# A change to a kernel

A Trainium2 kernel in Tile for eight cores. Each change is traced through the code before it is run; then its result is given, and at the end why.

## The inputs

From the reference program:

~~~python
D_MODEL = 1024
BATCH = 1
SEQ = 1024
DEPTH = 2
N_MIXERS = 2
N_LRU_LAYERS = (DEPTH + 1) // 2
N_SB_LAYERS = DEPTH // 2
LRU_HEADS = max(4, D_MODEL // 64)
LRU_BLOCK = max(16, (((4 * D_MODEL) // 3) // LRU_HEADS) // 16 * 16)
LRU_WIDTH = LRU_HEADS * LRU_BLOCK
LRU_C = 8.0
CONV_WIDTH = 4
SB_HEAD_DIM = 64
SB_HEADS = max(4, D_MODEL // SB_HEAD_DIM)
SB_WIDTH = SB_HEADS * SB_HEAD_DIM
Q_BLOCK = 128
RMS_EPS = 1e-6
kernel_name = "hybrid_rglru_stickbreaking_trunk"
_drawn_inputs = setup_float32
def setup_float32(seed: int = 0) -> dict:
    key = jax.random.key(0)
    ks = jax.random.split(key, 12)
    f32 = jnp.float32
    x = jax.random.normal(ks[0], (BATCH, SEQ, D_MODEL), f32)
    norm_g = 1.0 + 0.02 * jax.random.normal(ks[1], (DEPTH, D_MODEL), f32)
    final_norm_g = 1.0 + 0.02 * jax.random.normal(ks[2], (D_MODEL,), f32)
    lru_w_in = jax.random.normal(ks[3], (N_LRU_LAYERS, D_MODEL, 2 * LRU_WIDTH), f32) * D_MODEL ** -0.5
    lru_conv_w = jax.random.normal(ks[4], (N_LRU_LAYERS, CONV_WIDTH, LRU_WIDTH), f32) * CONV_WIDTH ** -0.5
    lru_conv_b = 0.01 * jax.random.normal(ks[5], (N_LRU_LAYERS, LRU_WIDTH), f32)
    lru_w_gates = jax.random.normal(ks[6], (N_LRU_LAYERS, LRU_HEADS, LRU_BLOCK, 2 * LRU_BLOCK), f32) * LRU_BLOCK ** -0.5
    lru_b_gates = 0.01 * jax.random.normal(ks[7], (N_LRU_LAYERS, LRU_HEADS, 2 * LRU_BLOCK), f32)
    u = jax.random.uniform(ks[8], (N_LRU_LAYERS, LRU_WIDTH), f32, minval=0.9, maxval=0.999)
    a0 = u ** (1.0 / LRU_C)
    lru_lambda = jnp.log(a0) - jnp.log1p(-a0)
    lru_w_out = jax.random.normal(ks[9], (N_LRU_LAYERS, LRU_WIDTH, D_MODEL), f32) * LRU_WIDTH ** -0.5
    sb_w_in = jax.random.normal(ks[10], (N_SB_LAYERS, D_MODEL, 4 * SB_WIDTH), f32) * D_MODEL ** -0.5
    sb_w_out = jax.random.normal(ks[11], (N_SB_LAYERS, SB_WIDTH, D_MODEL), f32) * SB_WIDTH ** -0.5
    return {"x": x, "norm_g": norm_g, "final_norm_g": final_norm_g,
            "lru_w_in": lru_w_in, "lru_conv_w": lru_conv_w, "lru_conv_b": lru_conv_b,
            "lru_w_gates": lru_w_gates, "lru_b_gates": lru_b_gates, "lru_lambda": lru_lambda,
            "lru_w_out": lru_w_out, "sb_w_in": sb_w_in, "sb_w_out": sb_w_out}
def setup_float32(seed=0):
    import zlib
    import numpy as np
    out = dict(_drawn_inputs(seed))
    spreads = {}
    factors = {'norm_g': 3.594, 'final_norm_g': 2.784, 'lru_b_gates': 8.0}
    for name, (base, spread) in spreads.items():
        noise = np.random.default_rng([zlib.crc32(name.encode()), seed]).standard_normal(out[name].shape)
        drawn = base * np.exp(spread * noise) if base else spread * noise
        out[name] = __import__('jax').numpy.asarray(drawn.astype(out[name].dtype))
    for name, factor in factors.items():
        out[name] = (out[name] * factor).astype(out[name].dtype)
    return out
def setup_inputs():
    return {k: jnp.asarray(v).astype(jnp.bfloat16) for k, v in setup_float32(0).items()}
~~~

## The kernel

This version passes the check below.

~~~python
from concourse import mybir
import concourse.bass as bass
from concourse.libnrt import (
    TRN2_NUM_CORES_PER_NODE,
    PhysicalAddress,
    get_dma_mask_from_physical,
    logical_to_physical_core_id,
)
BF = mybir.dt.bfloat16
F32 = mybir.dt.float32
AF = mybir.ActivationFunctionType
OP = mybir.AluOpType
GROUPS = [list(range(8))]
ALL = ("core_a", "core_b", "hbm")
EPS = 1e-6
BIG = 30000.0
def input_shard_spec():
    return {
        "lru_conv_w": (None, None, ALL),
        "lru_conv_b": (None, ALL),
        "lru_w_gates": (None, ALL, None, None),
        "lru_b_gates": (None, ALL, None),
        "lru_lambda": (None, ALL),
    }
def kernel(tc, ins, outs):
    nc = tc.nc
    V, S, G, T, SY = nc.vector, nc.scalar, nc.gpsimd, nc.tensor, nc.sync
    out = outs[0][0]
    x = ins["x"][0]
    from contextlib import ExitStack
    es = ExitStack()
    with es:
        wp = es.enter_context(tc.sbuf_pool(name="wp", bufs=1))
        wo1 = wp.tile([128, 10, 1024], BF, name="wo1")
        wo2 = wp.tile([128, 8, 1024], BF, name="wo2")
        sbw = wp.tile([128, 8, 512], BF, name="sbw")
        sbr = sbw
        h2T = [[wp.tile([128, 8, 2, 128], BF, name=f"h2T{f}{i}") for i in range(2)] for f in range(2)]
        rB = [wp.tile([128, 8, 65], F32, name=f"rB{f}") for f in range(2)]
        rbo = [wp.tile([128, 65], F32, name=f"rbo{f}") for f in range(2)]
        vr = [wp.tile([128, 4], F32, name=f"vr{f}") for f in range(2)]
        x2b = [[wp.tile([128, 256], BF, name=f"x2b{f}{i}") for i in range(2)] for f in range(2)]
        h2o = [[wp.tile([128, 2, 128], BF, name=f"h2o{f}{i}") for i in range(2)] for f in range(2)]
        xown = wp.tile([128, 2, 512], BF, name="xown")
        x2 = [wp.tile([128, 512], F32, name=f"x2{f}") for f in range(2)]
        fg = wp.tile([128, 512], BF, name="fg")
        sel2 = wp.tile([128, 128], F32, name="sel2")
        yg = [wp.tile([80, 8, 2, 64], BF, name=f"yg{f}") for f in range(2)]
        og = [wp.tile([128, 8, 64], BF, name=f"og{c}") for c in range(2)]
        ob = [wp.tile([128, 512], BF, name=f"ob{c}") for c in range(2)]
        sq2 = wp.tile([128, 512], BF, name="sq2")
        ident = wp.tile([128, 128], BF, name="ident")
        identf = wp.tile([128, 128], F32, name="identf")
        negtri = wp.tile([128, 128], BF, name="negtri")
        selw = wp.tile([128, 255], BF, name="selw")
        ygr = [wp.tile([128, 5, 2, 64], BF, name=f"ygr{f}") for f in range(2)]
        ogr = [wp.tile([128, 8, 64], BF, name=f"ogr{c}") for c in range(2)]
        kA = wp.tile([128, 2, 1024], BF, name="kA")
        qA = wp.tile([128, 2, 1024], BF, name="qA")
        mhalf = wp.tile([128, 8], F32, name="mhalf")
        stat2 = wp.tile([128, 8], F32, name="stat2")
        prm = wp.tile([128, 28], F32, name="prm")
        prmb = wp.tile([128, 28], BF, name="prmb")
        lru = ExitStack()
        lp = lru.enter_context(tc.sbuf_pool(name="lp", bufs=1))
        psm = lru.enter_context(tc.psum_pool(name="psm", bufs=5))
        pst = lru.enter_context(tc.psum_pool(name="pst", bufs=3))
        xs = [lp.tile([128, 1024], BF, name=f"x{i}") for i in range(8)]
        xT = [lp.tile([128, 8, 512], BF, name=f"xT{i}") for i in range(2)]
        wir = [lp.tile([128, 8, 160], BF, name=f"wir{i}") for i in range(2)]
        wx = lp.tile([128, 8, 2, 128], BF, name="wx")
        wc = lp.tile([128, 8, 128], BF, name="wc")
        rstdB = [lp.tile([128, 512], F32, name=f"rstdB{i}") for i in range(2)]
        xbs = [lp.tile([80, 1040], BF, name=f"xbs{i}") for i in range(2)]
        xc = [lp.tile([96, 1024], BF, name=f"xc{i}") for i in range(2)]
        wg = lp.tile([96, 2, 160], BF, name="wg")
        praw = [lp.tile([n, 128], BF, name=f"praw{i}") for i, n in enumerate((8, 2, 10, 8))]
        L = lp.tile([80, 2], F32, name="L")
        m4L = lp.tile([80, 2], F32, name="m4L")
        p2L = lp.tile([80, 2], F32, name="p2L")
        diag = lp.tile([80, 8, 80], BF, name="diag")
        ssq = [lp.tile([128, 4], F32, name=f"ssq{i}") for i in range(2)]
        rs = [lp.tile([128, 4], F32, name=f"rs{i}") for i in range(2)]
        thg = [lp.tile([80, 512], BF, name=f"thg{h}") for h in range(2)]
        junk = lp.tile([128, 512], BF, name="junk")
        sqj = lp.tile([128, 1024], BF, name="sqj")
        def quad(name, dt):
            return [[lp.tile([80, 512], dt, name=f"{name}{h}{f}") for f in range(2)] for h in range(2)]
        thr, thi, av = quad("thr", F32), quad("thi", BF), quad("av", F32)
        Wv = thr
        sg, p1, qq = quad("sg", BF), quad("p1", BF), quad("qq", BF)
        gs = [[lp.tile([96, 512], BF, name=f"gs{h}{f}") for f in range(2)] for h in range(2)]
        hh, sW = quad("hh", BF), quad("sW", BF)
        def warm(n):
            pw = psm.tile([128, 512], F32, name="pw", tag="m")
            for _ in range(n):
                T.matmul(pw[:], lhsT=junk[:, 0:128], rhs=junk[:], start=True, stop=True)
        ms = ExitStack()
        ms.enter_context(tc.manual_schedule())
        V.memset(ident[:], 1.0)
        V.memset(praw[1][:], 0.0)
        V.memset(praw[2][:], 0.0)
        V.memset(junk[:], 0.0)
        S.dma_start(out=praw[1][0:2, 0:80], in_=ins["lru_lambda"][0].rearrange("(h p) -> h p", p=80))
        S.activation(L[:], junk[0:80, 0:2], AF.Softplus)
        for i in range(4):
            SY.dma_start(out=xs[i][:], in_=x[128 * i:128 * i + 128, :])
        SY.dma_start(out=praw[0][:], in_=ins["norm_g"][0].rearrange("(k p) -> k p", p=128))
        SY.dma_start(out=praw[2][0:8, 0:80], in_=ins["lru_conv_w"][0].rearrange("k (h p) -> (k h) p", p=80))
        SY.dma_start(out=praw[2][8:10, 0:80], in_=ins["lru_conv_b"][0].rearrange("(h p) -> h p", p=80))
        pid = G.partition_id()
        G.affine_select(out=ident[:], in_=ident[:], pattern=[[1, 128]], base=0, channel_multiplier=-1,
                        compare_op=OP.is_equal, fill=0.0)
        def load_wi(p):
            G.dma_start(out=wir[p][:, :, 0:160], in_=ins["lru_w_in"][0][:, bass.ds(pid * 160 + 1280 * p, 160)].rearrange("(k p) c -> p k c", p=128))
        load_wi(0)
        load_wi(1)
        G.memset(mhalf[:], -0.5)
        G.memset(xc[0][64:96], 1.0)
        G.memset(xc[1][64:96], 1.0)
        V.memset(wx[:, :, :, 80:96], 0.0)
        def selects():
            G.memset(negtri[:], -1.0)
            G.affine_select(out=negtri[:], in_=negtri[:], pattern=[[-1, 128]], base=0, channel_multiplier=1,
                            compare_op=OP.is_gt, fill=0.0)
            for h in range(2):
                rows = slice(64 - 64 * h, 96 - 64 * h)
                G.memset(kA[rows, h], -1.0)
                G.affine_select(out=kA[rows, h].rearrange("p (j s) -> p j s", s=128),
                                in_=kA[rows, h].rearrange("p (j s) -> p j s", s=128),
                                pattern=[[-1, 8], [0, 128]], base=0, channel_multiplier=1,
                                compare_op=OP.is_gt, fill=0.0)
        def load_sbw(w):
            G.dma_start(out=sbr[:, :, 128 * w:128 * w + 128],
                        in_=ins["sb_w_in"][0][:, bass.ds(pid * 128 + 1024 * w, 128)].rearrange("(k p) c -> p k c", p=128))
        V.tensor_copy(identf[:], ident[:])
        V.tensor_copy(sel2[:], ident[:])
        V.tensor_copy(sel2[0:64, 64:128], ident[0:64, 0:64])
        V.tensor_copy(sel2[64:128, 0:64], ident[64:128, 64:128])
        V.memset(xbs[0][:, 0:3], 0.0)
        V.memset(xbs[1][:, 0:3], 0.0)
        warm(5)
        def rsqrt(dst, src, n):
            V.tensor_scalar(out=src, in0=src, scalar1=1.0 / 1024.0, scalar2=EPS, op0=OP.mult, op1=OP.add)
            G.tensor_tensor(out=dst, in0=src, in1=mhalf[:, 0:n], op=OP.pow)
        def SQ(i):
            S.activation(sqj[:], xs[i][:], AF.Square, accum_out=ssq[i // 4][:, i % 4:i % 4 + 1])
        def TR(i):
            pt = pst.tile([128, 8, 128], BF, name="pt")
            for k in range(8):
                T.transpose(pt[:, k], xs[i][:, 128 * k:128 * k + 128], ident[:])
            V.tensor_copy(xT[i // 4][:, :, 128 * (i % 4):128 * (i % 4) + 128], pt[:])
        def BC(hf):
            pb = psm.tile([128, 512], F32, name="pb", tag="m")
            for i in range(4):
                T.matmul(pb[:, 128 * i:128 * i + 128], lhsT=rs[hf][:, i:i + 1].to_broadcast([128, 128]),
                         rhs=identf[:], start=True, stop=True)
            V.tensor_copy(rstdB[hf][:], pb[:])
        lhs = {(0, 0): lambda k: wx[:, k, 0, 0:80], (0, 1): lambda k: wx[:, k, 0, 0:112], (1, 0): lambda k: wx[:, k, 1],
               (1, 1): lambda k: wx[:, k, 1, 0:112], (2, 0): lambda k: wc[:, k], (2, 1): lambda k: wc[:, k]}
        rows = {(0, 0): 80, (0, 1): 112, (1, 0): 128, (1, 1): 112, (2, 0): 128, (2, 1): 128}
        def inproj(w, hf, bc=None, ps=None, ks=range(8)):
            if ps is None:
                ps = psm.tile([128, 512], F32, name="ps", tag="m")
            for k in ks:
                T.matmul(ps[0:rows[w, hf]], lhsT=lhs[w, hf](k), rhs=xT[hf][:, k], start=(k == 0), stop=(k == 7))
                if bc is not None and k == 5:
                    BC(bc)
            return ps
        def XBE(ps, h, f):
            V.tensor_tensor(out=xbs[h][:, 3 + 512 * f:3 + 512 * f + 512], in0=ps[0:80], in1=rstdB[f][0:80], op=OP.mult)
        def GX(ps, f, h):
            V.tensor_tensor(out=gs[h][f][64:80], in0=ps[96:112], in1=rstdB[f][96:112], op=OP.mult)
        pcs = {}
        def CONV(h, f, bias=True):
            pc = psm.tile([80, 512], F32, name="pc", tag="m")
            for k in range(4):
                T.matmul(pc[:], lhsT=diag[:, 2 * k + h], rhs=xbs[h][:, 512 * f + k:512 * f + k + 512], start=(k == 0), stop=(k == 3))
            pcs[h, f] = pc
            if bias:
                BIAS(h, f)
        def BIAS(h, f):
            pc = pcs[h, f]
            V.tensor_scalar(out=xc[h][0:80, 512 * f:512 * f + 512], in0=pc[:], scalar1=prm[0:80, 18 + h:19 + h], scalar2=None, op0=OP.add)
        def GATES(h, f):
            t = slice(512 * f, 512 * f + 512)
            pr = psm.tile([80, 512], F32, name="pr", tag="m")
            T.matmul(pr[:], lhsT=wg[0:81, h, 0:80], rhs=xc[h][0:81, t], start=True, stop=True)
            pi = psm.tile([80, 512], F32, name="pi", tag="m")
            T.matmul(pi[:], lhsT=wg[0:81, h, 80:160], rhs=xc[h][0:81, t], start=True, stop=True)
            S.activation(thr[h][f][:], pr[:], AF.Tanh, scale=0.5)
            S.activation(thi[h][f][:], pi[:], AF.Tanh, scale=0.5)
            S.activation(av[h][f][:], thr[h][f][:], AF.Exp, scale=m4L[:, h:h + 1], bias=m4L[:, h:h + 1])
            S.activation(Wv[h][f][:], thr[h][f][:], AF.Tanh, scale=p2L[:, h:h + 1], bias=p2L[:, h:h + 1])
        def P1(h, f):
            t = slice(512 * f, 512 * f + 512)
            G.tensor_scalar(out=thi[h][f][:], in0=thi[h][f][:], scalar1=1.0, scalar2=1.0, op0=OP.mult, op1=OP.add)
            G.tensor_tensor(out=p1[h][f][:], in0=thi[h][f][:], in1=xc[h][0:80, t], op=OP.mult)
        def SQRT(h, f):
            S.activation(sW[h][f][:], Wv[h][f][:], AF.Sqrt, scale=0.25)
        def QQ(h, f):
            V.scalar_tensor_tensor(out=qq[h][f][:], in0=av[h][f][:], scalar=1.0, in1=p1[h][f][:], op0=OP.add, op1=OP.mult)
        def SCAN(h, f):
            V.tensor_tensor(out=qq[h][f][:], in0=sW[h][f][:], in1=qq[h][f][:], op=OP.mult)
            V.tensor_tensor_scan(out=hh[h][f][:], data0=av[h][f][:], data1=qq[h][f][:],
                                 initial=(0.0 if f == 0 else hh[h][0][:, 511:512]), op0=OP.mult, op1=OP.add)
        def GE(pg, h, f):
            r = slice(64 * h, 64 * h + 64)
            V.tensor_tensor(out=gs[h][f][0:64], in0=pg[r], in1=rstdB[f][r], op=OP.mult)
        def TG(h, f):
            if f == 0:
                S.activation(thg[h][:], gs[h][f][0:80], AF.Tanh, scale=0.5)
                G.tensor_scalar(out=thg[h][:], in0=thg[h][:], scalar1=0.5, scalar2=0.5, op0=OP.mult, op1=OP.add)
                G.tensor_tensor(out=sg[h][f][:], in0=thg[h][:], in1=gs[h][f][0:80], op=OP.mult)
            else:
                S.activation(sg[h][f][:], gs[h][f][0:80], AF.Silu)
        def YG(h, f):
            V.tensor_tensor(out=yg[f][:, :, h], in0=hh[h][f][:].rearrange("p (s t) -> p s t", t=64),
                            in1=sg[h][f][:].rearrange("p (s t) -> p s t", t=64), op=OP.mult)
        def foldsb(k):
            V.tensor_scalar(out=sbw[:, k], in0=sbr[:, k], scalar1=prm[:, 20 + k:21 + k], scalar2=None, op0=OP.mult)
        def fold(ks):
            for k in ks:
                V.tensor_scalar(out=wx[:, k, :, 0:80], in0=wir[0][:, k].rearrange("p (h c) -> p h c", h=2), scalar1=prm[:, k:k + 1],
                                scalar2=None, op0=OP.mult)
        def foldg():
            w4 = wir[1][:].rearrange("p k (h c) -> p k h c", h=2)
            for h in range(2):
                V.tensor_tensor(out=wx[:, :, 1 - h, 96:112], in0=w4[:, :, h, 64:80],
                                in1=prmb[:, 0:8].unsqueeze(2).to_broadcast([128, 8, 16]), op=OP.mult)
            V.tensor_copy(wx[:, :, 1, 112:128], wx[:, :, 0, 96:112])
        def foldc():
            w4 = wir[1][:].rearrange("p k (h c) -> p k h c", h=2)
            for k in range(8):
                G.tensor_scalar(out=wc[:, k].rearrange("p (h c) -> p h c", h=2), in0=w4[:, k, :, 0:64], scalar1=prm[:, k:k + 1],
                                scalar2=1.0, op0=OP.mult, op1=OP.mult)
        def small(i, n, lo):
            pp = psm.tile([128, n], BF, name="pp", tag="m")
            T.transpose(pp[:], praw[i][:], ident[0:n, 0:n])
            V.tensor_copy(prm[:, lo:lo + n], pp[:])
            V.tensor_copy(prmb[:, lo:lo + n], pp[:])
        for i in range(4):
            SQ(i)
            if i == 0:
                for m in range(4, 8):
                    SY.dma_start(out=xs[m][:], in_=x[128 * m:128 * m + 128, :])
                SY.dma_start(out=praw[3][:], in_=ins["norm_g"][1].rearrange("(k p) -> k p", p=128))
                SY.dma_start(out=wg[0:80], in_=ins["lru_w_gates"][0].rearrange("h i o -> i h o"))
                SY.dma_start(out=wg[80:81], in_=ins["lru_b_gates"][0].unsqueeze(0))
                for R in range(8):
                    SY.dma_start(out=wo1[16 * R:16 * R + 16],
                                 in_=ins["lru_w_out"][0][R * 160:R * 160 + 160].rearrange("(b a) d -> a b d", a=16))
            TR(i)
            if i == 0:
                small(1, 2, 8)
                S.activation(L[:], prm[0:80, 8:10], AF.Softplus, scale=-1.0)
        small(0, 8, 0)
        warm(1)
        fold(range(5))
        rsqrt(rs[0][:], ssq[0][:], 4)
        fold(range(5, 8))
        for i in range(4, 8):
            SQ(i)
        xh = x.rearrange("(f s) c -> s f c", f=2)
        for n in range(2):
            G.dma_start(out=xown[64 * n:64 * n + 64], in_=xh[bass.ds(pid * 64, 64), :, 512 * n:512 * n + 512])
        for n in range(2):
            SY.dma_start(out=fg[64 * n:64 * n + 64], in_=ins["final_norm_g"][512 * n:512 * n + 512].unsqueeze(0).to_broadcast([64, 512]))
        V.tensor_scalar(out=m4L[:], in0=L[:], scalar1=-4.0, scalar2=None, op0=OP.mult)
        V.tensor_scalar(out=p2L[:], in0=L[:], scalar1=2.0, scalar2=None, op0=OP.mult)
        x00 = inproj(0, 0)
        foldc()
        small(2, 10, 10)
        foldg()
        V.tensor_tensor(out=diag[:], in0=ident[0:80, 0:80].unsqueeze(1).to_broadcast([80, 8, 80]),
                        in1=prmb[0:80, 10:18].unsqueeze(2).to_broadcast([80, 8, 80]), op=OP.mult)
        BC(0)
        XBE(x00, 0, 0)
        x10 = inproj(1, 0)
        CONV(0, 0, False)
        XBE(x10, 1, 0)
        BIAS(0, 0)
        CONV(1, 0)
        load_sbw(0)
        load_sbw(1)
        rsqrt(rs[1][:], ssq[1][:], 4)
        GATES(0, 0)
        P1(0, 0)
        load_sbw(3)
        V.tensor_tensor(out=gs[0][0][64:96], in0=x10[96:128], in1=rstdB[0][96:128], op=OP.mult)
        TR(4)
        GATES(1, 0)
        P1(1, 0)
        gd = psm.tile([128, 512], F32, name="gd", tag="m")
        T.matmul(gd[0:16], lhsT=ident[64:96, 80:96], rhs=gs[0][0][64:96], start=True, stop=True)
        g0 = inproj(2, 0)
        V.tensor_copy(gs[1][0][64:80], gd[0:16])
        TR(5)
        BC(1)
        GE(g0, 0, 0)
        GE(g0, 1, 0)
        TR(6)
        TG(0, 0)
        TG(1, 0)
        TR(7)
        small(3, 8, 20)
        load_sbw(2)
        QQ(0, 0)
        SQRT(0, 0)
        SQRT(1, 0)
        x01 = inproj(0, 1)
        QQ(1, 0)
        SCAN(0, 0)
        YG(0, 0)
        SCAN(1, 0)
        YG(1, 0)
        XBE(x01, 0, 1)
        x11 = inproj(1, 1)
        GX(x01, 1, 1)
        XBE(x11, 1, 1)
        CONV(0, 1)
        GX(x11, 1, 0)
        g1 = inproj(2, 1)
        GATES(0, 1)
        with tc.collective(replica_groups=GROUPS, sems=8,
                           shared_outs=[t[:] for t in (*ygr, *h2T[0], *h2T[1], *rB)]) as cc:
            sA, sH, sR = cc.sems[0:2], cc.sems[2:6], cc.sems[6:8]
            def a2a1(f):
                n = cc.remote_dma_broadcast_einops(ygr[f][:], yg[f][:], remote_sem=sA[f],
                                                   rearrange="R (b a) S h t -> S (R a) b h t", sizes={"a": 16})
                cc.wait_inc(sA[f], n, acquire=[ygr[f][:]])
            def omm(f, i, po):
                for j in range(10):
                    for n in range(2):
                        T.matmul(po[64 * n:64 * n + 64], lhsT=ygr[f][:, j % 5, j // 5],
                                 rhs=wo1[:, j, 512 * n + 256 * i:512 * n + 256 * i + 256], start=(j == 0), stop=(j == 9))
                V.tensor_tensor(out=x2b[f][i][:], in0=po[:], in1=xown[:, f, 256 * i:256 * i + 256], op=OP.add)
            na = {}
            def otr(f, i, pt, eng=S):
                for k in range(2):
                    T.transpose(pt[:, k], x2b[f][i][:, 128 * k:128 * k + 128], ident[:])
                (S.copy if eng is S else V.tensor_copy)(h2o[f][i][:], pt[:])
                na[f, i] = cc.remote_dma_broadcast_einops(h2T[f][i][:], h2o[f][i][:], remote_sem=sH[2 * f + i],
                                                          repeat="R p k t -> S p R k t")
            def ostat(f, po):
                for i in range(2):
                    t = slice(256 * i, 256 * i + 256)
                    V.tensor_tensor(out=x2[f][:, t], in0=po[i][:], in1=xown[:, f, t], op=OP.add)
            def osq(f):
                S.activation(sq2[:], x2[f][:], AF.Square, accum_out=stat2[:, f:f + 1])
            def orstd(f, p1_):
                T.matmul(p1_, lhsT=sel2[:], rhs=stat2[:, f:f + 1], start=True, stop=True)
                V.tensor_scalar(out=stat2[:, f:f + 1], in0=p1_, scalar1=1.0 / 1024.0, scalar2=EPS, op0=OP.mult, op1=OP.add)
                G.tensor_tensor(out=rbo[f][:, 64:65], in0=stat2[:, f:f + 1], in1=mhalf[:, 0:1], op=OP.pow)
            def orB(f, p2_):
                T.matmul(p2_, lhsT=rbo[f][0:64, 64:65].to_broadcast([64, 128]), rhs=identf[0:64, 0:64], start=True, stop=True)
                V.tensor_copy(rbo[f][:, 0:64], p2_)
                n = cc.remote_dma_broadcast_einops(rB[f][:], rbo[f][:], remote_sem=sR[f], repeat="R p t -> S p R t")
                cc.wait_inc(sR[f], n, acquire=[rB[f][:]])
            def hwait(f, i):
                cc.wait_inc(sH[2 * f + i], na[f, i], acquire=[h2T[f][i][:]])
            a2a1(0)
            selects()
            P1(0, 1)
            for k in (0, 1, 4, 5):
                foldsb(k)
            po0 = [psm.tile([128, 256], F32, name="po", tag="m") for _ in range(2)]
            omm(0, 0, po0[0])
            omm(0, 1, po0[1])
            otr(0, 0, pst.tile([128, 2, 128], BF, name="pt2", tag="pt"), V)
            otr(0, 1, pst.tile([128, 2, 128], BF, name="pt2", tag="pt"), V)
            ostat(0, po0)
            osq(0)
            CONV(1, 1)
            pb = psm.tile([128, 512], F32, name="pb0", tag="m")
            orstd(0, pb[:, 0:1])
            GATES(1, 1)
            pb = psm.tile([128, 512], F32, name="pb0", tag="m")
            orB(0, pb[:, 0:64])
            GE(g1, 0, 1)
            GE(g1, 1, 1)
            for k in (2, 3, 6, 7):
                foldsb(k)
            P1(1, 1)
            QQ(0, 1)
            SQRT(0, 1)
            SQRT(1, 1)
            QQ(1, 1)
            TG(0, 1)
            TG(1, 1)
            SCAN(0, 1)
            SCAN(1, 1)
            YG(0, 1)
            YG(1, 1)
            a2a1(1)
            lru.close()
            ap = es.enter_context(tc.sbuf_pool(name="ap", bufs=1))
            ar = es.enter_context(tc.sbuf_pool(name="ar", bufs=6))
            ph = ExitStack()
            pa = es.enter_context(tc.psum_pool(name="pa", bufs=2))
            pz = es.enter_context(tc.psum_pool(name="pz", bufs=2))
            pm = ph.enter_context(tc.psum_pool(name="pm", bufs=2))
            qP = ap.tile([128, 1024], BF, name="qP")
            kP = ap.tile([128, 1024], BF, name="kP")
            vT = ap.tile([128, 8, 128], BF, name="vT")
            sgt = ap.tile([128, 1024], BF, name="sgt")
            gt = ap.tile([128, 1024], BF, name="gt")
            tg = ap.tile([128, 1024], BF, name="tg")
            x3 = [ap.tile([128, 512], F32, name=f"x3{c}") for c in range(2)]
            sr = ap.tile([128, 4], F32, name="sr")
            epst = ap.tile([128, 1], F32, name="epst")
            oall = ap.tile([128, 2, 7, 512], BF, name="oall")
            V.memset(epst[:], EPS)
            def proj(w, c, i, ps):
                for k in range(2):
                    for n in range(2):
                        T.matmul(ps[:], lhsT=sbw[:, 4 * n + 2 * i + k, 128 * w:128 * w + 128], rhs=h2T[c][i][:, :, k, 64 * n:64 * n + 64],
                                 start=(i == 0 and k == 0 and n == 0), stop=(i == 1 and k == 1 and n == 1))
                return ps
            def rBc(c):
                return rB[c][:, :, 0:64]
            def c4(ap_):
                return ap_.rearrange("p (r t) -> p r t", t=64)
            def evq(ps, c):
                V.scalar_tensor_tensor(out=c4(qP[:, 512 * c:512 * c + 512]), in0=c4(ps[:]), scalar=0.125, in1=rBc(c), op0=OP.mult, op1=OP.mult)
            def evk(ps, c):
                V.tensor_tensor(out=c4(kP[:, 512 * c:512 * c + 512]), in0=c4(ps[:]), in1=rBc(c), op=OP.mult)
            def evg(ps, c):
                V.tensor_tensor(out=c4(gt[:, 512 * c:512 * c + 512]), in0=c4(ps[:]), in1=rBc(c), op=OP.mult)
            def pad(c):
                for h in range(2):
                    r = slice(64 * h, 64 * h + 64)
                    t = slice(512 * c, 512 * c + 512)
                    V.tensor_copy(qA[r, h, t], qP[r, t])
                    V.tensor_copy(kA[r, h, t], kP[r, t])
            blist = [(c, j) for c in range(2) for j in range(4 * c + 4)]
            blocks = {}
            def geom(c, j):
                lo = max(128 * j, 512 * c)
                return lo, 512 * (c + 1) - lo
            def phase1(c, j):
                lo, w = geom(c, j)
                z = pz.tile([128, 2, 512], F32, name="z", tag="z")
                for h in range(2):
                    r = slice(64 * h, 64 * h + 64)
                    T.matmul(z[:, h, 0:w], lhsT=kP[r, 128 * j:128 * j + 128], rhs=qP[r, lo:lo + w], start=True, stop=True)
                spf = ap.tile([128, 2, w], F32, name=f"spf{c}_{j}")
                sp = ap.tile([128, 2, w], BF, name=f"sp{c}_{j}")
                S.activation(spf[:], z[:, :, 0:w], AF.Softplus)
                if 128 * j >= 512 * c:
                    G.affine_select(out=sp[:, :, 0:128], in_=spf[:, :, 0:128], pattern=[[0, 2], [1, 128]], base=0,
                                    channel_multiplier=-1, compare_op=OP.is_gt, fill=0.0)
                    G.affine_select(out=spf[:, :, 0:128], in_=spf[:, :, 0:128], pattern=[[0, 2], [1, 128]], base=0,
                                    channel_multiplier=-1, compare_op=OP.is_gt, fill=BIG)
                    if w > 128:
                        V.tensor_copy(sp[:, :, 128:w], spf[:, :, 128:w])
                else:
                    G.tensor_copy(sp[:], spf[:])
                blocks[c, j] = (spf, sp)
            pR = {}
            def rsum(c):
                pR = pa.tile([128, 512], F32, name="pR", tag="av")
                m = 2 * c + 2
                for j in range(m):
                    for g in range(2):
                        for h in range(2):
                            o = 64 - 64 * h + 32 * g
                            i = j + m * g
                            lo, w = geom(c, i)
                            T.matmul(pR[o:o + 32, 512 - w:512], lhsT=selw[:, 127 - i:159 - i], rhs=blocks[c, i][1][:, h],
                                     start=(j == 0), stop=(j == m - 1))
                for h in range(2):
                    o = 64 - 64 * h
                    if c == 0:
                        V.tensor_copy(qA[o:o + 32, h, 0:256], pR[o:o + 32, 0:256])
                        V.tensor_copy(qA[o:o + 64, h, 256:512], pR[o:o + 64, 256:512])
                    else:
                        V.tensor_copy(qA[o:o + 64, h, 512:1024], pR[o:o + 64])
            pv = {}
            def vproj(j):
                c = j // 4
                if j % 4 == 0:
                    pv[c] = pa.tile([128, 4, 128], F32, name="pv", tag="av")
                m = 0
                for i in range(2):
                    for k in range(2):
                        for n in range(2):
                            for o in range(2):
                                T.matmul(pv[c][64 * o:64 * o + 64, j % 4], lhsT=h2T[c][i][:, 2 * (j % 4) + o, k, 64 * n:64 * n + 64],
                                         rhs=sbw[:, 4 * n + 2 * i + k, 256:384], start=(m == 0), stop=(m == 7))
                            m += 1
                if j % 4 == 3:
                    V.tensor_copy(vr[c][0:64], rB[c][0:64, 0::2, 64])
                    V.tensor_copy(vr[c][64:128], rB[c][64:128, 1::2, 64])
                    V.tensor_tensor(out=vT[:, 4 * c:4 * c + 4], in0=pv[c][:], in1=vr[c][:].unsqueeze(2).to_broadcast([128, 4, 128]), op=OP.mult)
            hwait(0, 0)
            hwait(0, 1)
            q0 = pm.tile([128, 512], F32, name="pq", tag="mm")
            k0 = pm.tile([128, 512], F32, name="pq", tag="mm")
            g0 = pa.tile([128, 512], F32, name="pg", tag="av")
            for i in range(2):
                for w, ps in ((0, q0), (1, k0), (3, g0)):
                    proj(w, 0, i, ps)
            evq(q0, 0)
            evk(k0, 0)
            evg(g0, 0)
            V.memset(qA[:], 0.0)
            V.memset(selw[:], 0.0)
            V.memset(selw[:, 127:128], 1.0)
            for h in range(2):
                o = 64 - 64 * h
                V.tensor_copy(kA[o + 32:o + 64, h], kA[o:o + 32, h])
            for j in range(4):
                vproj(j)
            phase1(0, 0)
            phase1(0, 1)
            po1 = [pm.tile([128, 512], F32, name="po1", tag="mm")[:, 0:256] for i in range(2)]
            omm(1, 0, po1[0])
            omm(1, 1, po1[1])
            zt = pa.tile([128, 2, 512], BF, name="pt1", tag="av")
            for i in range(2):
                otr(1, i, zt[:, i, 0:256].rearrange("p (k t) -> p k t", k=2), V)
            ostat(1, po1)
            osq(1)
            pad(0)
            phase1(0, 2)
            phase1(0, 3)
            pb = pa.tile([128, 512], F32, name="pb1", tag="av")
            orstd(1, pb[:, 0:1])
            rsum(0)
            orB(1, pb[:, 64:128])
            hwait(1, 0)
            hwait(1, 1)
            G.dma_start(out=wo2[:], in_=ins["sb_w_out"][0].rearrange("(k p) d -> p k d", p=128))
            V.memset(oall[:], 0.0)
        with tc.collective(replica_groups=GROUPS, sems=5, shared_outs=[t[:] for t in (*ogr, oall)]) as cc:
            sO, sF = cc.sems[0:2], cc.sems[2:5]
            q1 = pm.tile([128, 512], F32, name="pq", tag="mm")
            k1 = pm.tile([128, 512], F32, name="pq", tag="mm")
            for i in range(2):
                for w, ps in ((0, q1), (1, k1)):
                    proj(w, 1, i, ps)
            evq(q1, 1)
            evk(k1, 1)
            vproj(4)
            phase1(1, 0)
            phase1(1, 1)
            vproj(5)
            vproj(6)
            phase1(1, 2)
            phase1(1, 3)
            vproj(7)
            pad(1)
            phase1(1, 4)
            phase1(1, 5)
            g1 = pa.tile([128, 512], F32, name="pg", tag="av")
            for i in range(2):
                proj(3, 1, i, g1)
            evg(g1, 1)
            phase1(1, 6)
            phase1(1, 7)
            pav, zs = {}, []
            def scores(c, j):
                lo, w = geom(c, j)
                spf, sp = blocks[c, j]
                z = (pz, pz, pz3)[len(zs) % 3].tile([128, 2, 512], F32, name="z2", tag="z")
                zs.append(z)
                for h in range(2):
                    T.matmul(z[:, h, 0:w], lhsT=kA[:, h, 128 * j:128 * j + 128], rhs=qA[:, h, lo:lo + w], start=True, stop=False)
                    T.matmul(z[:, h, 0:w], lhsT=negtri[:], rhs=sp[:, h], start=False, stop=True)
                V.tensor_tensor(out=spf[:], in0=z[:, :, 0:w], in1=spf[:], op=OP.subtract)
                att = ar.tile([128, 2, 512], BF, name="att")
                S.activation(att[:, :, 0:w], spf[:], AF.Exp)
                blocks[c, j] = att
            def av_(c, j):
                lo, w = geom(c, j)
                if c not in pav:
                    pav[c] = pa.tile([128, 512], F32, name="pav", tag="av")
                for h in range(2):
                    T.matmul(pav[c][64 * h:64 * h + 64, 512 - w:512], lhsT=vT[:, j, 64 * h:64 * h + 64], rhs=blocks[c, j][:, h, 0:w],
                             start=(j == 0), stop=(j == 4 * c + 3))
            def ogout(c):
                t = slice(512 * c, 512 * c + 512)
                V.tensor_tensor(out=og[c][:].rearrange("p s t -> p (s t)"), in0=pav[c][:], in1=sgt[:, t], op=OP.mult)
                n = cc.remote_dma_broadcast_einops(ogr[c][:], og[c][:], remote_sem=sO[c], rearrange="R p S t -> S p R t")
                cc.wait_inc(sO[c], n, acquire=[ogr[c][:]])
            def gate(c):
                t = slice(512 * c, 512 * c + 512)
                S.activation(tg[:, t], gt[:, t], AF.Tanh, scale=0.5)
                G.tensor_scalar(out=tg[:, t], in0=tg[:, t], scalar1=0.5, scalar2=0.5, op0=OP.mult, op1=OP.add)
                G.tensor_tensor(out=sgt[:, t], in0=tg[:, t], in1=gt[:, t], op=OP.mult)
            ph.close()
            pz3 = es.enter_context(tc.psum_pool(name="pz3", bufs=1))
            order = [(0, j) for j in range(4)] + [(1, j) for j in range(8)]
            def S_(*idx):
                for i in idx:
                    scores(*order[i])
            def A_(*idx):
                for i in idx:
                    av_(*order[i])
            gate(0)
            S_(0, 1)
            rsum(1)
            S_(2)
            gate(1)
            S_(3)
            A_(0)
            S_(4, 5)
            A_(1, 2)
            S_(6, 7)
            A_(3, 4)
            ogout(0)
            S_(8, 9)
            A_(5, 6)
            S_(10, 11)
            A_(7, 8, 9, 10, 11)
            ogout(1)
            def o2mm(c, po, lo, w):
                for R in range(8):
                    for n in range(2):
                        T.matmul(po[64 * n:64 * n + 64], lhsT=ogr[c][:, R], rhs=wo2[:, R, 512 * n + lo:512 * n + lo + w],
                                 start=(R == 0), stop=(R == 7))
                t = slice(lo, lo + w)
                V.tensor_tensor(out=x3[c][:, t], in0=po, in1=x2[c][:, t], op=OP.add)
            def arms(m, sends, waited):
                for arm in tc.SwitchCoreId([mybir.EngineType.Pool], n=TRN2_NUM_CORES_PER_NODE):
                    rank = arm.logical % 8
                    first = arm.logical - rank
                    phys = [logical_to_physical_core_id(first + r, arm.node_id_4, trn_type="TRN2") for r in range(8)]
                    masks = [get_dma_mask_from_physical(p, phys[0]) for p in phys]
                    if rank == 0:
                        if m == 0:
                            cc.wait_entry_barrier(synchronizes=[oall[:]])
                        c, lo, w = waited
                        cc.wait_inc(sF[m], sum(bin(k).count("1") for k in masks[1:]), acquire=[oall[:, c, :, lo:lo + w]])
                    else:
                        pa_ = PhysicalAddress.from_phys(phys[0], node_id=arm.node_id_4)
                        for sem, c, lo, w in sends:
                            cc.remote_dma(oall[:, c, rank - 1, lo:lo + w], ob[c][:, lo:lo + w], remote_sem=sF[sem],
                                          pid=pa_.pnc, routing_id=pa_.rid, dma_engine_mask=masks[rank])
            def store(c, lo, w):
                for n in range(2):
                    d = slice(512 * n + lo, 512 * n + lo + w)
                    SY.dma_start(out=out[512 * c + 64:512 * c + 512, d].rearrange("(r t) d -> t r d", t=64),
                                 in_=oall[64 * n:64 * n + 64, c, :, lo:lo + w])
            def own(c):
                for n in range(2):
                    SY.dma_start(out=out[512 * c:512 * c + 64, 512 * n:512 * n + 512], in_=ob[c][64 * n:64 * n + 64])
            po = pa.tile([128, 512], F32, name="po2", tag="av")
            o2mm(0, po[:], 0, 512)
            S.activation(sr[:, 2:3], epst[:], AF.Sqrt)
            S.activation(sq2[:], x3[0][:], AF.Square, accum_out=stat2[:, 4:5])
            pb = pz3.tile([128, 2, 512], F32, name="pb3", tag="z")
            T.matmul(pb[:, 0, 0:1], lhsT=sel2[:], rhs=stat2[:, 4:5], start=True, stop=True)
            S.activation(sr[:, 0:1], pb[:, 0, 0:1], AF.Sqrt, bias=epst[:], scale=1.0 / 1024.0)
            V.reciprocal(sr[:, 1:2], sr[:, 0:1])
            V.scalar_tensor_tensor(out=ob[0][:], in0=x3[0][:], scalar=sr[:, 1:2], in1=fg[:], op0=OP.mult, op1=OP.mult)
            for i in range(2):
                t = slice(256 * i, 256 * i + 256)
                po = pz.tile([128, 2, 512], F32, name="po3", tag="z")
                o2mm(1, po[:, 0, 0:256], 256 * i, 256)
                S.activation(sq2[:, t], x3[1][:, t], AF.Square, accum_out=stat2[:, 5 + i:6 + i])
            V.tensor_tensor(out=x3[1][:, 0:256], in0=x3[1][:, 0:256], in1=fg[:, 0:256], op=OP.mult)
            for i in range(2):
                T.matmul(pb[:, 1, 0:1], lhsT=sel2[:], rhs=stat2[:, 5 + i:6 + i], start=(i == 0), stop=(i == 1))
            S.activation(sr[:, 2:3], pb[:, 1, 0:1], AF.Sqrt, bias=epst[:], scale=1.0 / 1024.0)
            V.reciprocal(sr[:, 3:4], sr[:, 2:3])
            V.tensor_scalar(out=ob[1][:, 0:256], in0=x3[1][:, 0:256], scalar1=sr[:, 3:4], scalar2=None, op0=OP.mult)
            V.scalar_tensor_tensor(out=ob[1][:, 256:512], in0=x3[1][:, 256:512], scalar=sr[:, 3:4], in1=fg[:, 256:512], op0=OP.mult, op1=OP.mult)
            arms(0, [(0, 0, 0, 512)], (0, 0, 512))
            arms(1, [(1, 1, 0, 256), (2, 1, 256, 256)], (1, 0, 256))
            arms(2, [], (1, 256, 256))
        own(0)
        store(0, 0, 512)
        own(1)
        store(1, 0, 256)
        store(1, 256, 256)
        ms.close()
~~~

## The check

Each version is built for the chip and then run in the instruction-level simulator with its race detector on. The run must end, and the outputs must be finite and agree with the reference within bounds. A version can fail by a data race, a semaphore race, a deadlock, NaN or inf, wrong values, a read of memory that it has not written, or a refusal by the build. The simulator fills memory that was never written with NaN and refuses most reads of bytes that still belong to an earlier tile. Tile gives a tile its slot at its first write; tiles of one tag take their slots in the order in which the code first writes them, while other ready work may be reordered; a deadlock over slots is found when the kernel is built.

## Change 1, to the kernel above

~~~diff
--- before.py
+++ after.py
@@ -409,7 +409,7 @@
             x3 = [ap.tile([128, 512], F32, name=f"x3{c}") for c in range(2)]
             sr = ap.tile([128, 4], F32, name="sr")
             epst = ap.tile([128, 1], F32, name="epst")
-            oall = ap.tile([128, 2, 7, 512], BF, name="oall")
+            oall = wo1[:].rearrange("p j d -> p (j d)")[:, 0:7168].rearrange("p (c r d) -> p c r d", c=2, r=7)
             V.memset(epst[:], EPS)
             def proj(w, c, i, ps):
                 for k in range(2):
@@ -452,11 +452,14 @@
                                     channel_multiplier=-1, compare_op=OP.is_gt, fill=0.0)
                     G.affine_select(out=spf[:, :, 0:128], in_=spf[:, :, 0:128], pattern=[[0, 2], [1, 128]], base=0,
                                     channel_multiplier=-1, compare_op=OP.is_gt, fill=BIG)
-                    if w > 128:
-                        V.tensor_copy(sp[:, :, 128:w], spf[:, :, 128:w])
                 else:
                     G.tensor_copy(sp[:], spf[:])
                 blocks[c, j] = (spf, sp)
+            def sp1(c, j):
+                lo, w = geom(c, j)
+                spf, sp = blocks[c, j]
+                if 128 * j >= 512 * c and w > 128:
+                    V.tensor_copy(sp[:, :, 128:w], spf[:, :, 128:w])
             pR = {}
             def rsum(c):
                 pR = pa.tile([128, 512], F32, name="pR", tag="av")
@@ -489,10 +492,10 @@
                                 T.matmul(pv[c][64 * o:64 * o + 64, j % 4], lhsT=h2T[c][i][:, 2 * (j % 4) + o, k, 64 * n:64 * n + 64],
                                          rhs=sbw[:, 4 * n + 2 * i + k, 256:384], start=(m == 0), stop=(m == 7))
                             m += 1
-                if j % 4 == 3:
-                    V.tensor_copy(vr[c][0:64], rB[c][0:64, 0::2, 64])
-                    V.tensor_copy(vr[c][64:128], rB[c][64:128, 1::2, 64])
-                    V.tensor_tensor(out=vT[:, 4 * c:4 * c + 4], in0=pv[c][:], in1=vr[c][:].unsqueeze(2).to_broadcast([128, 4, 128]), op=OP.mult)
+            def vev(c):
+                V.tensor_copy(vr[c][0:64], rB[c][0:64, 0::2, 64])
+                V.tensor_copy(vr[c][64:128], rB[c][64:128, 1::2, 64])
+                V.tensor_tensor(out=vT[:, 4 * c:4 * c + 4], in0=pv[c][:], in1=vr[c][:].unsqueeze(2).to_broadcast([128, 4, 128]), op=OP.mult)
             hwait(0, 0)
             hwait(0, 1)
             q0 = pm.tile([128, 512], F32, name="pq", tag="mm")
@@ -505,11 +508,6 @@
             evk(k0, 0)
             evg(g0, 0)
             V.memset(qA[:], 0.0)
-            V.memset(selw[:], 0.0)
-            V.memset(selw[:, 127:128], 1.0)
-            for h in range(2):
-                o = 64 - 64 * h
-                V.tensor_copy(kA[o + 32:o + 64, h], kA[o:o + 32, h])
             for j in range(4):
                 vproj(j)
             phase1(0, 0)
@@ -517,48 +515,58 @@
             po1 = [pm.tile([128, 512], F32, name="po1", tag="mm")[:, 0:256] for i in range(2)]
             omm(1, 0, po1[0])
             omm(1, 1, po1[1])
+            vev(0)
             zt = pa.tile([128, 2, 512], BF, name="pt1", tag="av")
             for i in range(2):
                 otr(1, i, zt[:, i, 0:256].rearrange("p (k t) -> p k t", k=2), V)
             ostat(1, po1)
             osq(1)
-            pad(0)
+            sp1(0, 0)
+            sp1(0, 1)
             phase1(0, 2)
             phase1(0, 3)
+            pad(0)
+            V.memset(selw[:], 0.0)
+            V.memset(selw[:, 127:128], 1.0)
             pb = pa.tile([128, 512], F32, name="pb1", tag="av")
             orstd(1, pb[:, 0:1])
-            rsum(0)
-            orB(1, pb[:, 64:128])
+            sp1(0, 2)
             hwait(1, 0)
             hwait(1, 1)
-            G.dma_start(out=wo2[:], in_=ins["sb_w_out"][0].rearrange("(k p) d -> p k d", p=128))
-            V.memset(oall[:], 0.0)
-        with tc.collective(replica_groups=GROUPS, sems=5, shared_outs=[t[:] for t in (*ogr, oall)]) as cc:
-            sO, sF = cc.sems[0:2], cc.sems[2:5]
             q1 = pm.tile([128, 512], F32, name="pq", tag="mm")
             k1 = pm.tile([128, 512], F32, name="pq", tag="mm")
-            for i in range(2):
-                for w, ps in ((0, q1), (1, k1)):
-                    proj(w, 1, i, ps)
+            proj(0, 1, 0, q1)
+            proj(1, 1, 0, k1)
+            orB(1, pb[:, 64:128])
+            sp1(0, 3)
+            for h in range(2):
+                o = 64 - 64 * h
+                V.tensor_copy(kA[o + 32:o + 64, h], kA[o:o + 32, h])
+            G.dma_start(out=wo2[:], in_=ins["sb_w_out"][0].rearrange("(k p) d -> p k d", p=128))
+        with tc.collective(replica_groups=GROUPS, sems=5, shared_outs=[*(t[:] for t in ogr), oall]) as cc:
+            sO, sF = cc.sems[0:2], cc.sems[2:5]
+            proj(0, 1, 1, q1)
+            proj(1, 1, 1, k1)
             evq(q1, 1)
             evk(k1, 1)
-            vproj(4)
+            for j in range(4, 8):
+                vproj(j)
+            rsum(0)
             phase1(1, 0)
             phase1(1, 1)
-            vproj(5)
-            vproj(6)
-            phase1(1, 2)
-            phase1(1, 3)
-            vproj(7)
-            pad(1)
-            phase1(1, 4)
-            phase1(1, 5)
+            vev(1)
             g1 = pa.tile([128, 512], F32, name="pg", tag="av")
             for i in range(2):
                 proj(3, 1, i, g1)
+                for j in range(2 * i + 2, 2 * i + 4):
+                    phase1(1, j)
             evg(g1, 1)
-            phase1(1, 6)
-            phase1(1, 7)
+            sp1(1, 4)
+            pad(1)
+            for j in range(4, 8):
+                phase1(1, j)
+                if 4 < j:
+                    sp1(1, j)
             pav, zs = {}, []
             def scores(c, j):
                 lo, w = geom(c, j)
@@ -630,7 +638,7 @@
                     masks = [get_dma_mask_from_physical(p, phys[0]) for p in phys]
                     if rank == 0:
                         if m == 0:
-                            cc.wait_entry_barrier(synchronizes=[oall[:]])
+                            cc.wait_entry_barrier(synchronizes=[oall])
                         c, lo, w = waited
                         cc.wait_inc(sF[m], sum(bin(k).count("1") for k in masks[1:]), acquire=[oall[:, c, :, lo:lo + w]])
                     else:
@@ -671,8 +679,8 @@
             arms(1, [(1, 1, 0, 256), (2, 1, 256, 256)], (1, 0, 256))
             arms(2, [], (1, 256, 256))
         own(0)
+        own(1)
         store(0, 0, 512)
-        own(1)
         store(1, 0, 256)
         store(1, 256, 256)
         ms.close()
~~~

### Trace

1. Hunks in order.
 - `oall` becomes a view of `wo1` (first 7168 of 10240 columns); its own tile goes.
 - `phase1` loses the Vector copy into `sp[:, :, 128:w]`; the new `sp1(c, j)` holds it.
 - `vproj` loses its evacuation, now `vev(c)`.
 - The `selw` memsets and the `kA` row copies move later.
 - `vev(0)` follows `omm(1, ...)`. `sp1(0, 0..3)`, `pad(0)`, `orB` and `rsum(0)` are reordered, and `V.memset(oall[:], 0.0)` goes.
 - The half-0 projections of `q1`/`k1` move into the first collective.
 - The `phase1(1, j)` calls are regrouped around `g1`, with `sp1(1, j)` added.
 - `shared_outs` and `synchronizes` name `oall` without `[:]`. `own(1)` precedes the stores.

2. View of `wo1`. Its free size is 10·1024 = 10240 elements; the view takes 2·7·512 = 7168, so it is in range. The readers of `wo1` are the `omm(0, ...)` and `omm(1, ...)` matmuls, and the last of them is issued in the first collective. Can a peer's `cc.remote_dma(oall[:, c, rank - 1, ...])` land on core 0 while core 0's `omm(1)` still reads? Rank 0 has `cc.wait_entry_barrier(synchronizes=[oall])`, naming the same bytes, and core 0's sends of `h2o[1]` and later `ogr` depend on `omm(1)`. Peers need core 0's `ogr[0]`, reached through `x2b[1]`, `h2T[1]` and `q1`, before `ob[0]` exists. That data chain orders the writes after the reads. The removed memset left nothing that `store` needs: the seven slots and the column ranges waited on by `arms(0)`, `arms(1)` and `arms(2)` cover `oall`.

3. Tag "av" in `pa`, two slots. First writes: `g0`, `pv[0]`, `pt1`, `pb1`, `pv[1]`, `pR`, `pg`. `pt1` takes `g0`'s slot after `evg(g0, 0)`. `pb1` takes `pv[0]`'s slot; `vev(0)` is issued before it. `pv[1]` (at `vproj(4)`) takes `pt1`'s slot after the `otr` copies. `pR` takes `pb1`'s slot after `orB` copies `p2_`, and `orB` is earlier. `pg` takes `pR`'s slot after the copies in `rsum(0)`, which stands above it. No cycle here.

4. Tag "mm" in `pm`, two slots: `q0`, `k0`, two `po1`, then `q1`, `k1`. `ostat(1, po1)` is the last reader of both `po1` tiles and precedes the `q1` projection. The half-0 matmuls start the group (`i == 0`) and the half-1 matmuls stop it; `q1` and `k1` keep one bank each. The groups are not broken.

5. `orB(1)` now follows `hwait(1, 0)` and `hwait(1, 1)`. Do those waits need `orB`? They wait on `sH[2]` and `sH[3]`, fed by `otr(1, i)`, issued earlier on every core. `rB[1]` is first read by `evq(q1, 1)`, after the `sR[1]` wait in `orB`. This closes.

6. `kA` copies: they read rows `o:o+32`, written by `selects()`, and write rows `o+32:o+64` of half `h`, with `o = 64 - 64h`. `pad` writes rows `64h:64h+64` of half `h`, which are disjoint. The first reader is `scores`, later. `selw` is first read by `rsum(0)`, after its memsets. `qA` is still cleared before `pad(0)` and `rsum(0)`.

7. `sp` for c = 0. Widths for j = 0..3 are 512, 384, 256, 128. `sp1(0, 0)`, `sp1(0, 1)` and `sp1(0, 2)` fill columns 128 upward; for `sp1(0, 3)` w is 128 and nothing is due. All precede `rsum(0)`. Complete.

8. `sp` for c = 1, trips run by hand. `phase1(1, 0)` and `phase1(1, 1)` come first. In the `g1` loop, i = 0 gives `range(2, 4)`: blocks 2 and 3. i = 1 gives `range(4, 6)`: blocks 4 and 5. Then `sp1(1, 4)` runs, then `pad(1)`. Then `for j in range(4, 8)` calls `phase1(1, 4)` and `phase1(1, 5)` a second time, followed by 6 and 7. The `if 4 < j` guard gives `sp1` for 5, 6 and 7 only.

9. Does the second call merely rewrite the same tile? No: `phase1` executes `sp = ap.tile([128, 2, w], BF, name=f"sp{c}_{j}")` again and ends with `blocks[c, j] = (spf, sp)`. The second `sp1_4` is a new tile in a pool with `bufs=1`. Its name repeats, so it takes the slot of the first one once the first's accessors end. The accessors of the first tile are its `affine_select` and the `sp1(1, 4)` copy, both earlier, so the slot frees without deadlock.

10. Which bytes of the second `sp1_4` are written? `geom(1, 4)` gives lo = 512, w = 512. 128·4 >= 512, so the diagonal branch runs and writes `sp[:, :, 0:128]` only. Columns 128 to 511 of both heads wait for an `sp1(1, 4)`, and the only such call ran on the earlier tile. The slot may still hold the earlier copy's numerically right values, but they belong to the earlier tile.

11. Who reads them? `rsum(1)` has c = 1, m = 4; with j = 0, g = 1 it takes i = 4 and uses `rhs=blocks[c, i][1][:, h]`, the whole 512 columns. `scores(1, 4)` also reads `rhs=sp[:, h]`. Both read bytes of this tile that nothing wrote under it. `spf1_4` is whole, since `S.activation(spf[:], ...)` writes every column. Block 5 is rebuilt and `sp1(1, 5)` fills the new tile, so it is only wasted work.

12. Remaining place: `own(1)` before `store(0, ...)` reads `ob[1]`, which is written before `arms(0)`; only queue order on SP changes.

13. Ranking: every wait and slot checked closes, so the run should reach `rsum(1)`. There the read of `sp1_4` columns 128:512 is certain on every schedule, because no instruction writes them in the second tile. The forecast is a refused read of another tile's bytes or of unwritten memory.

Verdict before the run: it reads memory that it has not written, or goes out of bounds (chance of passing: 3 in 100).

### Result

The version read memory that it had not written, or went out of bounds.

~~~text
concourse.bass_interp.WorkerFailure: Worker process crashed during simulation: 1 (exit code 1), 2 (exit code 1), 3 (exit code 1), 4 (exit code 1), 5 (exit code 1), 6 (exit code 1), 7 (exit code 1), 8 (exit code 1)
Worker 1 raised RuntimeError: Attempt to read data for sbuf tensor sp1_4_1095 (id: 157) accessed memory that's potentially conflicting with
- sp1_4_1069 (line 448, id: 153)
(The other workers' errors are in this exception's `raised`, and on stderr.)
~~~

## Trying a fix

Steps 8 to 11 found this. The message's sp1_4_1095 is the second sp1_4, read while its bytes may still belong to sp1_4_1069, the first. The last loop must build only blocks 6 and 7; blocks 4 and 5, the latter repeated likewise, already exist.

~~~diff
--- before.py
+++ after.py
@@ -565,5 +565,6 @@
             pad(1)
             for j in range(4, 8):
-                phase1(1, j)
+                if 5 < j:
+                    phase1(1, j)
                 if 4 < j:
                     sp1(1, j)
~~~

Each of the eight blocks of c = 1 is now built once, and sp1 fills blocks 4 to 6 in the tiles that rsum(1) and scores read; block 7 has no remainder. Two z tiles and four sp and spf tiles fewer are asked for, so space does not grow. What remains is a fault hidden behind the first, most likely in the barrier over the oall view of wo1; the data chain there closes. Chance of passing: 86 in 100.

The patched version passed the check.

The pass, in the simulator and not on a chip, confirms the repeat as the fault. The patch cures it and gives up nothing the change set out to do, only the second builds. "must build only blocks 6 and 7" is false: a fill after every rebuild would also do. "the data chain there closes" is false: `ogr[0]` uses half 0 alone, and TensorE's issue order likely holds there.

## Why change 1 failed

The check refuses most reads of bytes that still belong to an earlier tile, even where the slot holds the right values. Before the change, each `phase1` call allocated and filled its own `sp`, once per block. By the code, likely only the checker objects: the leftover columns come from the same `kP`, `qP` and Softplus, and the new tile's first write waits for the old one's accessors. Not run on a chip.

The trace in hindsight. Step 2's conclusion stands with the pass, but two of its reasons are false. `ogr[0]` and `ob[0]` are computed from half 0 alone, so no data chain reaches them through `x2b[1]`, `h2T[1]` and `q1`; the order likely rests on TensorE running core 0's `omm(1, ...)` matmuls before its `scores(0, j)` matmuls, as the code issues them. The waited ranges cover `oall` on rank 0 only; on the other seven cores `store` reads the `wo1` weights that lie under the view, which are written. Steps 8 to 11 decide the case. Step 13's choice between the two kinds of refused read is settled by the message: the bytes belonged to another tile. Which matmul read first is not named; issue order makes `rsum(1)` likely, as in step 13. The patched version keeps the `wo1` view and the moved projections, so its pass agrees with the conclusions of steps 2 to 6, in the simulator only. It no longer repeats any build, so it does not test step 9.

To carry over. When the filling of a tile is split out of the function that allocates it, list the calls of both by index and check that for each allocation, repeats included, the bytes that a reader takes are written in that same tile before the read.
